# A change to a kernel

A Trainium2 kernel in Tile. Each change is traced through the code before it is run; then its result is given, and at the end why.

## The inputs

From the reference program:

~~~python
D_MODEL = 2048
BATCH = 1
SEQ = 512
DEPTH = 1
D_HGRN = D_MODEL // 2
HGRN_HEAD_DIM = 128
HGRN_HEADS = D_HGRN // HGRN_HEAD_DIM
D_CONV = D_MODEL - D_HGRN
D_MIX = D_HGRN + D_CONV
CONV_WIDTH = 3
CHUNK = 64
D_FF = -(-8 * D_MODEL // (3 * 256)) * 256
EPS = 1e-6
SPLIT_SIZES = (D_HGRN, D_HGRN, D_HGRN, D_HGRN, D_HGRN, D_CONV, D_CONV, D_CONV)
D_IN_PROJ = sum(SPLIT_SIZES)
SPLIT_OFFSETS = [int(o) for o in np.cumsum(SPLIT_SIZES)[:-1]]
kernel_name = "bidir_hgrn2_shortconv_hybrid"
_drawn_inputs = setup_inputs
def setup_inputs(seed: int = 0) -> dict:
    key = jax.random.key(seed)
    ks = jax.random.split(key, 12)
    f32 = jnp.float32
    nrm = lambda k, shape, fan_in: jax.random.normal(k, shape, f32) * (fan_in ** -0.5)
    return {
        "x": jax.random.normal(ks[0], (BATCH, SEQ, D_MODEL), f32),
        "attn_norm_w": 1.0 + 0.02 * jax.random.normal(ks[1], (DEPTH, D_MODEL), f32),
        "w_in": nrm(ks[2], (DEPTH, D_MODEL, D_IN_PROJ), D_MODEL),
        "lb_fwd": 0.1 * jax.random.normal(ks[3], (DEPTH, D_HGRN), f32),
        "lb_bwd": 0.1 * jax.random.normal(ks[4], (DEPTH, D_HGRN), f32),
        "hgrn_norm_w": 1.0 + 0.02 * jax.random.normal(ks[5], (DEPTH, D_HGRN), f32),
        "conv_w": nrm(ks[6], (DEPTH, CONV_WIDTH, D_CONV), CONV_WIDTH),
        "w_out": nrm(ks[7], (DEPTH, D_MIX, D_MODEL), D_MIX),
        "ffn_norm_w": 1.0 + 0.02 * jax.random.normal(ks[8], (DEPTH, D_MODEL), f32),
        "w_gate_up": nrm(ks[9], (DEPTH, D_MODEL, 2 * D_FF), D_MODEL),
        "w_down": nrm(ks[10], (DEPTH, D_FF, D_MODEL), D_FF),
        "final_norm_w": 1.0 + 0.02 * jax.random.normal(ks[11], (D_MODEL,), f32),
    }
def setup_inputs(seed=0):
    import zlib
    import numpy as np
    out = dict(_drawn_inputs(seed))
    spreads = {}
    factors = {'hgrn_norm_w': 7.588, 'ffn_norm_w': 4.744, 'final_norm_w': 2.903}
    for name, (base, spread) in spreads.items():
        noise = np.random.default_rng([zlib.crc32(name.encode()), seed]).standard_normal(out[name].shape)
        drawn = base * np.exp(spread * noise) if base else spread * noise
        out[name] = __import__('jax').numpy.asarray(drawn.astype(out[name].dtype))
    for name, factor in factors.items():
        out[name] = (out[name] * factor).astype(out[name].dtype)
    return out
~~~

## The kernel

This version passes the check below. Lines that stand in the diff are not repeated here, as marked.

~~~python
import math
from contextlib import ExitStack
import concourse.bass as bass
import concourse.tile as tile
from concourse import mybir
F32 = mybir.dt.float32
F32R = mybir.dt.float32r
I32 = mybir.dt.int32
AF = mybir.ActivationFunctionType
ALU = mybir.AluOpType
PSUM = bass.MemoryType.PSUM
DRAM = bass.MemoryType.DRAM
P = 128
T = 512
DM = 2048
KT = DM // P
NH = 8
NCV = 8
# ... lines 19 to 25 stand in the diff
    a = t[:]
    return bass.AP(a.tensor, a.offset + off, [list(a.ap[0])] + [list(d) for d in dims])
# ... lines 28 to 51 stand in the diff
        self.sm = c.tile([P, NSM], F32, name="sm")
# ... lines 53 to 148 stand in the diff
        ms = self.const.tile([P, 4], F32, tag="rs_ms", name=self.nm("ms"), bufs=2)
        nc.vector.tensor_scalar(out=ms[:, :g], in0=ps[:, :g], scalar1=1.0 / n, scalar2=EPS,
                                op0=ALU.mult, op1=ALU.add)
        rc = self.const.tile([P, 4], F32, tag="rs_rc", name=self.nm("rc"), bufs=2)
        nc.gpsimd.tensor_tensor(out=rc[:, :g], in0=ms[:, :g], in1=self.mhalf[:, :g], op=ALU.pow)
        diag = self.slot()
# ... lines 155 to 187 stand in the diff
                for g in range(4):
                    dims = [[2 * B, P // (2 * B)], [T + B, 2], [1, B]]
                    nc.tensor.matmul(ps[:, g * P:(g + 1) * P], kc[:, g * P:(g + 1) * P],
                                     vap(Qt, g * P, dims), start=True, stop=True)
# ... lines 192 to 198 stand in the diff
                    nc.tensor.matmul(ps[:, g * P:(g + 1) * P], Kt[:, d, g * P:(g + 1) * P],
                                     Qt[:, 1 - d, t * P:(t + 1) * P], start=True, stop=True)
                nc.scalar.copy(vap(A, P, [[1280, 2], [384, 2], [1, P]]),
# ... lines 202 to 208 stand in the diff
                        nc.tensor.matmul(ps[:, j * 256:(j + 1) * 256],
                                         Kt[:, d, s * P:(s + 1) * P],
                                         Qt[:, 1 - d, tq:tq + 256], start=True, stop=True)
                    nc.scalar.copy(A[:, 2 * d:2 * d + 2, tq:tq + 256],
                                   vap(ps, 0, [[256, 2], [1, 256]]))
# ... lines 214 to 308 stand in the diff
                                    scalar1=k.omlb[:, c:c + 1], scalar2=k.lb[:, c:c + 1],
# ... lines 310 to 426 stand in the diff
    c = np.ascontiguousarray
    cols = lambda v: np.asarray(v).reshape(-1, P).T
    x, w_in, w_out = np.asarray(x), np.asarray(w_in)[0], np.asarray(w_out)[0]
    wgu, wdn = np.asarray(w_gate_up)[0], np.asarray(w_down)[0]
    conv = np.asarray(conv_w)[0].reshape(3, 8, P).transpose(2, 1, 0).reshape(P, 24)
    small = np.concatenate([cols(attn_norm_w), cols(lb_fwd), cols(lb_bwd), cols(hgrn_norm_w), conv,
                            cols(ffn_norm_w), cols(final_norm_w)], axis=1)
    win = w_in.reshape(KT, P, 64, P)
    order = []
    for h in range(NH):
        order += [h, 8 + h, 16 + h, 32 + h]
# ... lines 438 to 444 stand in the diff
        "wi": c(wi),
        "wp": c(wp),
        "wo": c(w_out.reshape(KT, P, KT, P).transpose(2, 1, 0, 3).reshape(KT, P, DM)),
        "wg": c(wgu.reshape(KT, P, 2 * FT, P).transpose(2, 1, 0, 3).reshape(2 * FT, P, DM)),
        "wd": c(wdn.reshape(FT, P, KT, P).transpose(2, 1, 0, 3).reshape(KT, P, DFF)),
    }
def kernel(**inputs):
    import numpy as np
    import concourse.bacc as _bacc
    from concourse.bass_utils import run_bass_kernel_spmd as _run
    arrays = layout(**inputs)
    nc = _bacc.Bacc("TRN2", target_bir_lowering=False, num_devices=1)
    args = [nc.dram_tensor(n, a.shape, mybir.dt.from_np(a.dtype), kind="ExternalInput").ap()
            for n, a in arrays.items()]
    args.append(nc.dram_tensor("outT", (KT, P, T), F32, kind="ExternalOutput").ap())
    with tile.TileContext(nc) as tc:
        body(tc, *args)
    r = _run(nc, [arrays], core_ids=[0])
    got = r.results[0]["outT"]
    return np.ascontiguousarray(got.reshape(DM, T).T).reshape(1, T, DM)
~~~

## The check

Each version is built for the chip and then run in the instruction-level simulator with its race detector on. The run must end, and the outputs must be finite and agree with the reference within bounds. A version can fail by a data race, a semaphore race, a deadlock, NaN or inf, wrong values, a read of memory that it has not written, or a refusal by the build. The simulator fills memory that was never written with NaN and refuses most reads of bytes that still belong to an earlier tile. Tile gives a tile its slot at its first write; tiles of one tag take their slots in the order in which the code first writes them, while other ready work may be reordered; a deadlock over slots is found when the kernel is built. The race detector takes semaphore waits and drains, with what follows from them, as order. Queue order serves between TensorE's matmuls and transposes, except in the row-tile case below; on another engine it does not order a compute instruction's write after an earlier compute instruction's read, whatever the distance. It also counts as data races, when nothing orders them, two engines on one PSUM bank and 32-partition quadrant, reads included; two matmuls from different row tiles of one tiling mode into one bank and quadrant; and two Pool instructions in which different Q7 cores both read or both write the same 16 partitions, the cores being counted from each operand's start partition. A wait on an engine's compute instruction covers its earlier compute instructions. Most reads of SBUF or PSUM bytes last written under another tensor's name are refused, padding included.

## Change 1, to the kernel above

~~~diff
--- before.py
+++ after.py
@@ -19,7 +19,12 @@
 DFF = 5632
 FT = DFF // P
 EPS = 1e-6
-KBLOCKS = [7, 7, 7, 7, 6, 6, 4]
+KBLOCKS = [16, 16, 12]
+H = T // 2
+QW = 8 * P
+PRE = 4
+RAWB, HLB = 3, 4
+SPN, TPN, HPN = 41, 10, 18
 C_ATT, C_LBF, C_LBB, C_HN, C_CV, C_FFN, C_FIN = 0, 16, 24, 32, 40, 64, 80
 NSM = 96
 def vap(t, off, dims):
@@ -28,24 +33,21 @@
 class K:
     def __init__(self, ctx, tc):
         self.tc, self.nc, self.ctx = tc, tc.nc, ctx
-        pool = lambda *a, **k: ctx.enter_context(tc.tile_pool(*a, **k))
-        self.const = pool(name="const", bufs=1)
-        self.wp = pool(name="wp", bufs=2)
-        self.sp = pool(name="sp", bufs=60)
-        self.ps = pool(name="ps", bufs=4, space=PSUM)
-        self.dp = pool(name="dp", bufs=1, space=DRAM)
         self.n = 0
+        self.const = self.pool(ctx, "const", 1)
+        self.wp = self.pool(ctx, "wp", 3)
+        self.dp = self.pool(ctx, "dp", 1, DRAM)
+    def pool(self, ctx, name, bufs, space=None, **kw):
+        if space is not None:
+            kw["space"] = space
+        return ctx.enter_context(self.tc.tile_pool(name=name, bufs=bufs, **kw))
     def nm(self, s):
         self.n += 1
         return f"{s}_{self.n}"
-    def slot(self, dt=F32, shape=(P, T)):
-        return self.sp.tile(list(shape), dt, tag="s", name=self.nm("s"))
-    def gps(self):
-        return self.ps.tile([P, T], F32, tag="g", name=self.nm("g"), bufs=4)
-    def rps(self):
-        return self.ps.tile([P, T], F32, tag="r", name=self.nm("r"), bufs=3)
-    def mps(self):
-        return self.ps.tile([P, T], F32, tag="m", name=self.nm("m"), bufs=1)
+    def slot(self, dt=F32, pool=None):
+        return (pool or self.tp).tile([P, T], dt, tag="s", name=self.nm("s"))
+    def bank(self, tag):
+        return self.ps.tile([P, T], F32, tag=tag, name=self.nm(tag), bufs=self.banks[tag])
     def constants(self, small):
         nc = self.nc
         c = self.const
@@ -53,96 +55,103 @@
         nc.scalar.dma_start(out=self.sm, in_=small)
         self.ones = c.tile([P, P], F32, name="ones")
         nc.gpsimd.memset(self.ones, 1.0)
-        eq = []
+        self.ident = c.tile([P, P], F32, name="ident")
+        self.block_diag(self.ident, 1)
+        self.mhalf = c.tile([P, 4], F32, name="mhalf")
+        nc.vector.memset(self.mhalf, -0.5)
+    def block_diag(self, e, B):
+        nc = self.nc
+        n = P // B
+        nc.gpsimd.affine_select(e, self.ones, [[-B, n], [0, B]], ALU.is_ge, 0.0, 0, 1)
+        nc.gpsimd.affine_select(e, e, [[B, n], [0, B]], ALU.is_ge, 0.0, B - 1, -1)
+    def rec_constants(self, pool):
+        nc = self.nc
+        self.masks = []
+        prev = self.ident
         for lb in range(7):
-            B = 1 << lb
-            n = P // B
-            e = c.tile([P, P], F32, name=f"eq{B}")
-            pat = [[-B, n], [0, B]]
-            nc.gpsimd.affine_select(e, self.ones, pat, ALU.is_ge, 0.0, 0, 1)
-            pat = [[B, n], [0, B]]
-            nc.gpsimd.affine_select(e, e, pat, ALU.is_ge, 0.0, B - 1, -1)
-            eq.append(e)
-        eq.append(self.ones)
-        self.ident = eq[0]
-        self.masks = []
-        for lb in range(7):
-            m = c.tile([P, P], I32, name=f"mask{lb}")
-            nc.vector.tensor_tensor(out=m, in0=eq[lb + 1], in1=eq[lb], op=ALU.subtract)
+            if lb < 6:
+                e = pool.tile([P, P], F32, tag="eq", name=f"eq{lb}", bufs=2)
+                self.block_diag(e, 2 << lb)
+            else:
+                e = self.ones
+            m = pool.tile([P, P], I32, name=f"mask{lb}")
+            nc.vector.tensor_tensor(out=m, in0=e, in1=prev, op=ALU.subtract)
             self.masks.append(m)
-        self.mhalf = c.tile([P, 16], F32, name="mhalf")
-        nc.vector.memset(self.mhalf, -0.5)
-        d = c.tile([P, 16], F32, name="lb_d")
+            prev = e
+        d = pool.tile([P, 16], F32, name="lb_d")
         lb = self.sm[:, C_LBF:C_LBF + 16]
         nc.vector.tensor_tensor(out=d, in0=lb, in1=lb, op=ALU.subtract)
-        base = c.tile([P, 16], F32, name="lb_base")
+        base = pool.tile([P, 16], F32, name="lb_base")
         nc.vector.memset(base, math.e)
-        ex = c.tile([P, 16], F32, name="lb_e")
+        ex = pool.tile([P, 16], F32, name="lb_e")
         nc.gpsimd.tensor_tensor(out=ex, in0=base, in1=d, op=ALU.pow)
-        rs = c.tile([P, 16], F32, name="lb_r")
+        rs = pool.tile([P, 16], F32, name="lb_r")
         nc.vector.reciprocal(out=rs, in_=ex)
         nc.vector.tensor_tensor(out=ex, in0=ex, in1=rs, op=ALU.mult)
-        self.lb = c.tile([P, 16], F32, name="lb")
+        self.lb = pool.tile([P, 16], F32, name="lb")
         nc.vector.tensor_tensor(out=self.lb, in0=ex, in1=ex, op=ALU.subtract)
-        self.omlb = c.tile([P, 16], F32, name="omlb")
+        self.omlb = pool.tile([P, 16], F32, name="omlb")
         nc.vector.tensor_scalar(out=self.omlb, in0=self.lb, scalar1=-1.0, scalar2=1.0,
                                 op0=ALU.mult, op1=ALU.add)
-    def split(self, src, n, eng_hi=None):
-        nc = self.nc
-        hi = self.wp.tile([P, DM], F32R, tag="hi", name=self.nm("hi"))
-        lo = self.wp.tile([P, DM], F32R, tag="lo", name=self.nm("lo"))
-        nc.scalar.copy(hi[:, :n], src[:, :n])
-        nc.vector.tensor_tensor(out=lo[:, :n], in0=src[:, :n], in1=hi[:, :n].bitcast(F32),
-                                op=ALU.subtract)
+    def sub(self, out, a, b):
+        self.nc.vector.tensor_tensor(out=out, in0=a, in1=b, op=ALU.subtract)
+    def add(self, out, a, b):
+        self.nc.vector.tensor_tensor(out=out, in0=a, in1=b, op=ALU.add)
+    def mul(self, out, a, b):
+        self.nc.vector.tensor_tensor(out=out, in0=a, in1=b, op=ALU.mult)
+    def split(self, hi, lo, src):
+        self.nc.scalar.copy(hi, src)
+        self.sub(lo, src, hi.bitcast(F32))
+    def split_scaled(self, hi, lo, src, w):
+        self.nc.scalar.activation(hi, src, AF.Copy, scale=w)
+        self.nc.vector.scalar_tensor_tensor(out=lo, in0=src, scalar=w, in1=hi.bitcast(F32),
+                                            op0=ALU.mult, op1=ALU.subtract)
+    def hl(self, src, w=None, pool=None):
+        pool = pool or self.sp
+        hi, lo = self.slot(F32R, pool), self.slot(F32R, pool)
+        if w is None:
+            self.split(hi, lo, src)
+        else:
+            self.split_scaled(hi, lo, src, w)
         return hi, lo
-    def weights(self, dram, n=DM, pieces=1):
-        nc = self.nc
-        raw = self.wp.tile([P, DM], F32, tag="raw", name=self.nm("raw"))
-        hi = self.wp.tile([P, DM], F32R, tag="hi", name=self.nm("hi"))
-        lo = self.wp.tile([P, DM], F32R, tag="lo", name=self.nm("lo"))
+    def load(self, dram, n=DM, pieces=1):
+        raw = self.wp.tile([P, DM], F32, tag="raw", name=self.nm("raw"), bufs=RAWB)
         c = n // pieces
         for i in range(pieces):
             s = slice(i * c, (i + 1) * c)
-            nc.sync.dma_start(out=raw[:, s], in_=dram[:, s])
-            nc.scalar.copy(hi[:, s], raw[:, s])
-            nc.vector.tensor_tensor(out=lo[:, s], in0=raw[:, s], in1=hi[:, s].bitcast(F32),
-                                    op=ALU.subtract)
+            self.nc.sync.dma_start(out=raw[:, s], in_=dram[:, s])
+        return raw
+    def wsplit(self, src, n=QW, pieces=1):
+        hi = self.wp.tile([P, QW], F32R, tag="hi", name=self.nm("hi"), bufs=HLB)
+        lo = self.wp.tile([P, QW], F32R, tag="lo", name=self.nm("lo"), bufs=HLB)
+        c = n // pieces
+        for i in range(pieces):
+            s = slice(i * c, (i + 1) * c)
+            self.split(hi[:, s], lo[:, s], src[:, s])
         return hi, lo
-    def mm3(self, out, ahi, alo, bhi, blo, start, stop):
+    def weights(self, dram, n=DM, pieces=1):
+        raw = self.load(dram, n, pieces)
+        p = max(1, pieces * QW // n)
+        return [self.wsplit(raw[:, c:min(c + QW, n)], min(QW, n - c), p) for c in range(0, n, QW)]
+    def mm3(self, out, ahi, alo, bhi, blo, start, stop, **kw):
         mm = self.nc.tensor.matmul
-        mm(out, ahi, bhi, start=start, stop=False)
-        mm(out, ahi, blo, start=False, stop=False)
-        mm(out, alo, bhi, start=False, stop=stop)
-    def gemm(self, w, act, t0=0, tn=T, out=None):
-        hi, lo = w
-        ps = self.gps()
+        mm(out, ahi, bhi, start=start, stop=False, **kw)
+        mm(out, ahi, blo, start=False, stop=False, **kw)
+        mm(out, alo, bhi, start=False, stop=stop, **kw)
+    def gemm(self, ws, act, t0=0, tn=T):
+        ps = self.bank("g")
         n = len(act)
         for k in range(n):
-            s = slice(k * P, (k + 1) * P)
+            hi, lo = ws[k // 8]
+            s = slice((k % 8) * P, (k % 8 + 1) * P)
             ah, al = act[k]
             self.mm3(ps[:, :tn], hi[:, s], lo[:, s], ah[:, t0:t0 + tn], al[:, t0:t0 + tn],
                      k == 0, k == n - 1)
         return ps
-    def hl_scaled(self, src, w):
-        nc = self.nc
-        hi, lo = self.slot(F32R), self.slot(F32R)
-        nc.scalar.activation(hi, src, AF.Copy, scale=w)
-        nc.vector.scalar_tensor_tensor(out=lo, in0=src, scalar=w, in1=hi.bitcast(F32),
-                                       op0=ALU.mult, op1=ALU.subtract)
-        return hi, lo
-    def hl(self, src, pool=None):
-        nc = self.nc
-        if pool is None:
-            hi, lo = self.slot(F32R), self.slot(F32R)
-        else:
-            hi, lo = (pool.tile([P, T], F32R, tag="h", name=self.nm("h")) for _ in range(2))
-        nc.scalar.copy(hi, src)
-        nc.vector.tensor_tensor(out=lo, in0=src, in1=hi.bitcast(F32), op=ALU.subtract)
-        return hi, lo
     def rstd(self, sq, n, tn=T):
         nc = self.nc
         g = tn // P
-        ps = self.mps()
+        ps = self.bank("m")
         for i in range(g):
             nc.tensor.matmul(ps[:, i:i + 1], sq[:, i * P:(i + 1) * P], self.ones[:, 0:1],
                              start=True, stop=True)
@@ -155,33 +164,31 @@
         nc.vector.tensor_tensor(
             out=vap(diag, 0, [[P, g], [1, P]]), in0=vap(self.ident, 0, [[0, g], [1, P]]),
             in1=vap(rc, 0, [[1, g], [0, P]]), op=ALU.mult)
-        pb = self.mps()
+        pb = self.bank("m")
         nc.tensor.matmul(pb[:, :tn], self.ones, diag[:, :tn], start=True, stop=True)
         return rc, pb
-    def mul(self, out, a, b, eng=None):
-        (eng or self.nc.vector).tensor_tensor(out=out, in0=a, in1=b, op=ALU.mult)
-    def recurrence(self, h, q, Kt, T1, V):
+    def recurrence(self, q, Kt, T1, V, res):
         nc = self.nc
         rp = self.rp
         Qt = rp.tile([P, 2, T], F32, tag="Q", name=self.nm("Q"))
-        nc.vector.tensor_tensor(out=Qt[:, 0, :], in0=q, in1=T1[:, 1, :], op=ALU.mult)
-        nc.vector.tensor_tensor(out=Qt[:, 1, :], in0=q, in1=T1[:, 0, :], op=ALU.mult)
+        self.mul(Qt[:, 0, :], q, T1[:, 1, :])
+        self.mul(Qt[:, 1, :], q, T1[:, 0, :])
         A = rp.tile([P, 4, T], F32, tag="A", name=self.nm("A"))
         kd = self.slot()
-        nc.vector.tensor_tensor(out=kd, in0=Kt[:, 0, :], in1=Kt[:, 1, :], op=ALU.add)
+        self.add(kd, Kt[:, 0, :], Kt[:, 1, :])
         self.mul(kd, kd, q)
-        dc = self.mps()
+        dc = self.bank("m")
         for g in range(4):
             nc.tensor.matmul(dc[:, g:g + 1], kd[:, g * P:(g + 1) * P], self.ones[:, 0:1],
                              start=True, stop=True)
         Ad = vap(A, 0, [[T + P, 4], [1, P]])
-        nc.vector.tensor_tensor(out=Ad, in0=vap(self.ident, 0, [[0, 4], [1, P]]),
-                                in1=vap(dc, 0, [[1, 4], [0, P]]), op=ALU.mult)
+        self.mul(Ad, vap(self.ident, 0, [[0, 4], [1, P]]), vap(dc, 0, [[1, 4], [0, P]]))
+        yield
         Tl, n = T1, T
         for lb in range(9):
             B = 1 << lb
             if B < P:
-                ps = self.rps()
+                ps = self.bank("r")
                 kc = self.slot()
                 nc.scalar.copy(vap(kc, 0, [[2 * B, T // (2 * B)], [B, 2], [1, B]]),
                                vap(Kt, 0, [[2 * B, T // (2 * B)], [T + B, 2], [1, B]]))
@@ -192,7 +199,7 @@
                 nc.vector.copy_predicated(Ad, vap(self.masks[lb], 0, [[0, 4], [1, P]]),
                                           vap(ps, 0, [[P, 4], [1, P]]))
             elif B == P:
-                ps = self.rps()
+                ps = self.bank("r")
                 for g in range(4):
                     d = g % 2
                     t = g ^ 1
@@ -202,7 +209,7 @@
                                vap(ps, 0, [[256, 2], [128, 2], [1, P]]))
             else:
                 for d in range(2):
-                    ps = self.rps()
+                    ps = self.bank("r")
                     tq = 256 * (1 - d)
                     for j in range(2):
                         s = 2 * d + j
@@ -214,95 +221,155 @@
                 break
             np_ = T // (2 * B)
             kap = vap(Kt, 0, [[T + B, 2], [2 * B, np_], [1, B]])
-            nc.vector.tensor_tensor(out=kap, in0=kap, op=ALU.mult,
-                                    in1=vap(Tl, 1, [[n - 1, 2], [2, np_], [0, B]]))
+            self.mul(kap, kap, vap(Tl, 1, [[n - 1, 2], [2, np_], [0, B]]))
             qb = vap(Qt, 0, [[2 * B, np_], [1, B]])
-            nc.vector.tensor_tensor(out=qb, in0=qb, op=ALU.mult,
-                                    in1=vap(Tl, n + 1, [[2, np_], [0, B]]))
+            self.mul(qb, qb, vap(Tl, n + 1, [[2, np_], [0, B]]))
             qf = vap(Qt, T + B, [[2 * B, np_], [1, B]])
-            nc.vector.tensor_tensor(out=qf, in0=qf, op=ALU.mult,
-                                    in1=vap(Tl, 0, [[2, np_], [0, B]]))
+            self.mul(qf, qf, vap(Tl, 0, [[2, np_], [0, B]]))
             if B < P:
                 Tn = rp.tile([P, 2, n // 2], F32, tag=f"T{n // 2}", name=self.nm("T"))
-                nc.vector.tensor_tensor(out=Tn, in0=vap(Tl, 0, [[n, 2], [2, n // 2]]),
-                                        in1=vap(Tl, 1, [[n, 2], [2, n // 2]]), op=ALU.mult)
+                self.mul(Tn, vap(Tl, 0, [[n, 2], [2, n // 2]]), vap(Tl, 1, [[n, 2], [2, n // 2]]))
                 Tl, n = Tn, n // 2
-        po = self.rps()
+            yield
+        po = self.bank("r")
         for s in range(4):
             nc.tensor.matmul(po, V[s], A[:, s, :], start=(s == 0), stop=(s == 3))
-        return po
+        res.append(po)
+        yield
 def body(tc, xT, small, wi, wp, wo, wg, wd, out):
     with ExitStack() as ctx:
         k = K(ctx, tc)
-        main(k, xT, small, wi, wp, wo, wg, wd, out)
-def main(k, xT, small, wi, wp, wo, wg, wd, out):
+        k.constants(small)
+        k.sp = k.pool(ctx, "sp", SPN)
+        k.tp = k.pool(ctx, "tp", TPN)
+        k.ps = k.pool(ctx, "ps", 1, PSUM)
+        k.banks = {"g": 4, "r": 3, "m": 1}
+        x1d = k.dp.tile([KT, P, T], F32, name="x1d")
+        xnd = k.dp.tile([KT, P, H], F32, name="xnd")
+        md = k.dp.tile([KT, P, T], F32, name="md")
+        hd = k.dp.tile([FT, P, T], F32, name="hd")
+        mhl = mixer(k, ctx, xT, wi, wp, md)
+        xn, forms, pre = out_proj(k, xT, mhl, wo, x1d, xnd, wg)
+        gate_up(k, xn, forms, pre, wg, hd)
+        down(k, hd, x1d, wd, out)
+def mixer(k, ctx, xT, wi, wp, md):
     nc = k.nc
-    k.constants(small)
+    rctx = ExitStack()
+    k.rp = k.pool(rctx, "rp", 1)
+    k.rec_constants(k.rp)
     sm = k.sm
-    col = lambda c: sm[:, c:c + 1]
+    col = lambda i: sm[:, i:i + 1]
     hT = []
     ssum = k.slot()
-    wfirst = []
-    raw0 = [k.wp.tile([P, DM], F32, tag="raw", name=k.nm("raw")) for _ in range(1)]
+    raw = [k.wp.tile([P, DM], F32, tag="raw", name=k.nm("raw"), bufs=RAWB) for _ in range(2)]
+    w0 = []
     for kt in range(KT):
         xs = k.slot()
         nc.sync.dma_start(out=xs, in_=xT[kt])
-        if kt < 4:
-            nc.sync.dma_start(out=raw0[0][:, kt * T:(kt + 1) * T],
-                              in_=wi[0, 0, :, kt * T:(kt + 1) * T])
-        hT.append(k.hl_scaled(xs, col(C_ATT + kt)))
+        if kt % 2 == 0:
+            j = kt // 2
+            s = slice((j % 4) * T, (j % 4 + 1) * T)
+            nc.sync.dma_start(out=raw[j // 4][:, s], in_=wi[0, j // 4, :, s])
+        hT.append(k.hl(xs, col(C_ATT + kt)))
+        if kt % 2 == 0:
+            if kt % 4 == 0:
+                w0.append([k.wp.tile([P, QW], F32R, tag=t, name=k.nm(t), bufs=HLB) for t in ("hi", "lo")])
+            d = slice((j % 2) * T, (j % 2 + 1) * T)
+            k.split(w0[-1][0][:, d], w0[-1][1][:, d], raw[j // 4][:, s])
         if kt == 0:
             nc.gpsimd.tensor_tensor(out=ssum, in0=xs, in1=xs, op=ALU.mult)
         else:
             sq = k.slot()
             nc.scalar.activation(sq, xs, AF.Square)
             nc.gpsimd.tensor_tensor(out=ssum, in0=ssum, in1=sq, op=ALU.add)
-        if kt < 4:
-            if kt == 0:
-                w0h = k.wp.tile([P, DM], F32R, tag="hi", name=k.nm("hi"))
-                w0l = k.wp.tile([P, DM], F32R, tag="lo", name=k.nm("lo"))
-            s = slice(kt * T, (kt + 1) * T)
-            nc.scalar.copy(w0h[:, s], raw0[0][:, s])
-            nc.vector.tensor_tensor(out=w0l[:, s], in0=raw0[0][:, s], in1=w0h[:, s].bitcast(F32),
-                                    op=ALU.subtract)
-    rcol, rps = k.rstd(ssum, DM)
-    R = k.slot()
-    nc.scalar.copy(R, rps)
-    V = []
-    for g in range(2):
-        pss = [k.gps() for _ in range(4)]
-        for c in range(4):
-            w = (w0h, w0l) if (g == 0 and c == 0) else k.weights(wi[g, c])
-            for kk in range(4):
-                kt = 4 * c + kk
-                bh, bl = w[0][:, kk * T:(kk + 1) * T], w[1][:, kk * T:(kk + 1) * T]
-                for t in range(4):
-                    s = slice(t * P, (t + 1) * P)
-                    k.mm3(pss[t], hT[kt][0][:, s], hT[kt][1][:, s], bh, bl, kt == 0, kt == KT - 1)
+    RS = []
+    def values(g, w, first):
         vs = []
+        if first:
+            pss = [k.bank("g") for _ in range(4)]
+            order = [(kt, t) for kt in range(KT) for t in range(4)]
+        else:
+            two = [k.bank("g") for _ in range(2)]
+            pss = [two[t // 2] for t in range(4)]
+            order = [(kt, t) for t in range(4) for kt in range(KT)]
+        for kt, t in order:
+            hi, lo = w[kt // 4]
+            e = slice((kt % 4) * 256, (kt % 4 + 1) * 256)
+            s = slice(t * P, (t + 1) * P)
+            o = 0 if first else (t % 2) * 256
+            k.mm3(pss[t][:, o:o + 256], hT[kt][0][:, s], hT[kt][1][:, s], hi[:, e], lo[:, e],
+                  kt == 0, kt == KT - 1)
+        if first:
+            rcol, rps = k.rstd(ssum, DM)
+            R = k.slot(pool=k.sp)
+            nc.scalar.copy(R, rps)
+            rk = k.rp.tile([P, 4], F32, name="rk")
+            nc.vector.tensor_copy(out=rk, in_=rcol)
+            RS.extend([rk, R])
         for t in range(4):
-            v = k.slot()
-            nc.vector.tensor_scalar_mul(out=v, in0=pss[t], scalar1=rcol[:, t:t + 1])
+            o = 0 if first else (t % 2) * 256
+            v = k.rp.tile([P, 256], F32, tag="v", name=k.nm("v"), bufs=8)
+            nc.scalar.activation(v, pss[t][:, o:o + 256], AF.Copy, scale=RS[0][:, t:t + 1])
             vs.append(v)
-        V.append(vs)
-    mixed = []
-    def proj(i):
+        return vs
+    def proj(i, pool=None):
         ps = k.gemm(k.weights(wp[i]), hT)
-        z = k.slot()
-        k.mul(z, ps, R)
+        z = k.slot(pool=pool)
+        k.mul(z, ps, RS[1])
         return z
-    rctx = ExitStack()
-    k.rp = rctx.enter_context(k.tc.tile_pool(name="rp", bufs=1))
+    mixed = {}
+    mhl = []
+    def again(i):
+        if i in mixed:
+            m = mixed[i]
+        else:
+            m = k.slot()
+            nc.sync.dma_start(out=m, in_=md[i])
+        return k.hl(m, pool=k.hp if i < 9 else None)
+    def keep(i, m):
+        if i >= KT - 3:
+            mixed[i] = m
+        else:
+            nc.scalar.dma_start(out=md[i], in_=m)
+    def head_tail(h, po, gt):
+        o = k.slot()
+        nc.scalar.copy(o, po)
+        sq = k.slot()
+        nc.scalar.activation(sq, o, AF.Square)
+        _, pb = k.rstd(sq, P)
+        k.mul(o, o, pb)
+        m = o
+        nc.vector.scalar_tensor_tensor(out=m, in0=o, scalar=col(C_HN + h), in1=gt,
+                                       op0=ALU.mult, op1=ALU.mult)
+        keep(h, m)
+    pending = []
+    def advance(n):
+        while pending and n > 0:
+            gen = pending[0]
+            if next(gen, "end") == "end":
+                pending.pop(0)
+            n -= 1
+    def head_rest(h, q, Kt, T1, vs, gt):
+        res = []
+        yield from k.recurrence(q, Kt, T1, vs, res)
+        head_tail(h, res[0], gt)
+        yield
+    V = values(0, w0, True)
     for h in range(NH):
-        q = proj(4 * h)
+        hh = (h % 2) * P
+        vs = [v[:, hh:hh + P] for v in V]
+        q = proj(4 * h, k.sp)
         s = k.slot()
         nc.scalar.activation(s, q, AF.Sigmoid)
         k.mul(q, q, s)
+        advance(3)
         Kt = k.rp.tile([P, 2, T], F32, tag="K", name=k.nm("K"))
         T1 = k.rp.tile([P, 2, T], F32, tag="T512", name=k.nm("T1"))
         for d in range(2):
             z = proj(4 * h + 1 + d)
             c = d * 8 + h
+            if d == 0:
+                advance(100)
             nc.scalar.activation(T1[:, d, :], z, AF.Sigmoid)
             nc.scalar.activation(Kt[:, d, :], z, AF.Sigmoid, scale=-1.0)
             nc.vector.tensor_scalar(out=T1[:, d, :], in0=T1[:, d, :],
@@ -310,117 +377,225 @@
                                     op0=ALU.mult, op1=ALU.add)
             nc.vector.tensor_scalar_mul(out=Kt[:, d, :], in0=Kt[:, d, :],
                                         scalar1=k.omlb[:, c:c + 1])
-        gt = proj(4 * h + 3)
+        gt = proj(4 * h + 3, k.sp)
         s = k.slot()
         nc.scalar.activation(s, gt, AF.Sigmoid)
         k.mul(gt, gt, s)
-        hh = (h % 4) * P
-        po = k.recurrence(h, q, Kt, T1, [v[:, hh:hh + P] for v in V[h // 4]])
-        o = k.slot()
-        nc.scalar.copy(o, po)
-        sq = k.slot()
-        nc.scalar.activation(sq, o, AF.Square)
-        _, pb = k.rstd(sq, P)
-        k.mul(o, o, pb)
-        m = k.slot()
-        nc.vector.scalar_tensor_tensor(out=m, in0=o, scalar=col(C_HN + h), in1=gt,
-                                       op0=ALU.mult, op1=ALU.mult)
-        mixed.append(m)
-    for c in range(NCV):
-        b = proj(32 + 3 * c)
-        cg = proj(32 + 3 * c + 1)
-        hc = proj(32 + 3 * c + 2)
-        u = k.rp.tile([P, T + 2], F32, tag="u", name=k.nm("u"), bufs=2)
+        pending.append(head_rest(h, q, Kt, T1, vs, gt))
+        advance(3)
+        if h % 2 == 1 and h < NH - 1:
+            V = values((h + 1) // 2, [x for j in range(2) for x in k.weights(wi[(h + 1) // 2, j])], False)
+            advance(4)
+    for j in range(NCV):
+        b = proj(32 + 3 * j)
+        advance(3)
+        cg = proj(32 + 3 * j + 1)
+        advance(3)
+        hc = proj(32 + 3 * j + 2)
+        advance(3)
+        u = k.const.tile([P, T + 2], F32, tag="u", name=k.nm("u"), bufs=1)
         nc.vector.memset(u[:, 0:1], 0.0)
         nc.vector.memset(u[:, T + 1:T + 2], 0.0)
         k.mul(u[:, 1:T + 1], cg, hc)
-        w = [col(C_CV + 3 * c + j) for j in range(3)]
-        y = k.slot()
+        w = [col(C_CV + 3 * j + i) for i in range(3)]
+        y = k.slot(pool=k.sp if 8 + j >= KT - 3 else None)
         nc.vector.tensor_scalar_mul(out=y, in0=u[:, 0:T], scalar1=w[0])
-        for j in (1, 2):
-            nc.vector.scalar_tensor_tensor(out=y, in0=u[:, j:T + j], scalar=w[j], in1=y,
+        for i in (1, 2):
+            nc.vector.scalar_tensor_tensor(out=y, in0=u[:, i:T + i], scalar=w[i], in1=y,
                                            op0=ALU.mult, op1=ALU.add)
         k.mul(y, y, b)
-        mixed.append(y)
-    rctx.close()
-    hp = k.ctx.enter_context(k.tc.tile_pool(name="hp", bufs=14, reuse_waits="tile"))
-    mhl = [k.hl(m) for m in mixed]
-    x1d = k.dp.tile([KT, P, T], F32, name="x1d")
-    h2 = []
-    ssum = k.slot()
-    for e in range(KT):
-        w = k.weights(wo[e])
-        xs = k.slot()
-        nc.sync.dma_start(out=xs, in_=xT[e])
-        ps = k.gemm(w, mhl)
-        x1 = k.slot()
-        nc.vector.tensor_tensor(out=x1, in0=ps, in1=xs, op=ALU.add)
-        nc.scalar.dma_start(out=x1d[e], in_=x1)
-        h2.append(k.hl_scaled(x1, col(C_FFN + e)))
-        if e == 0:
-            nc.scalar.activation(ssum, x1, AF.Square)
-        else:
-            sq = k.slot()
-            nc.scalar.activation(sq, x1, AF.Square)
-            nc.vector.tensor_tensor(out=ssum, in0=ssum, in1=sq, op=ALU.add)
-    _, rps = k.rstd(ssum, DM)
-    R2 = k.slot()
-    nc.scalar.copy(R2, rps)
+        keep(8 + j, y)
+        if j == 1:
+            advance(100)
+            rctx.close()
+            k.hp = k.pool(ctx, "hp", HPN, reuse_waits="tile")
+        if j >= 1:
+            while len(mhl) < min(9, 2 * j):
+                mhl.append(again(len(mhl)))
+    while len(mhl) < KT:
+        mhl.append(again(len(mhl)))
+    return mhl
+def norm_rows(k, ssum):
+    _, pb = k.rstd(ssum, DM, H)
+    R = k.slot()
+    k.nc.scalar.copy(R[:, :H], pb[:, :H])
+    return R[:, :H]
+def out_proj(k, xT, mhl, wo, x1d, xnd, wg):
+    nc = k.nc
+    xn = []
+    F = {}
+    pre = {}
+    def form(name, j, src, pool=None):
+        f = k.slot(F32R, pool or k.sp)
+        k.split(f[:, :H], f[:, H:], src)
+        F[name, j] = (f[:, :H], f[:, H:])
+    def scale(h, R):
+        for kt in [j + 8 * i for j in range(8) for i in range(2)]:
+            x = xn[h][kt]
+            nc.vector.scalar_tensor_tensor(out=x, in0=x, scalar=k.sm[:, C_FFN + kt:C_FFN + kt + 1],
+                                           in1=R, op0=ALU.mult, op1=ALU.mult)
+            yield kt, x
+    for h in range(2):
+        ts = slice(h * H, (h + 1) * H)
+        pairs = [k.slot(pool=k.sp) for _ in range(8)]
+        xn.append([pairs[kt % 8][:, (kt // 8) * H:(kt // 8 + 1) * H] for kt in range(KT)])
+        ssum = k.slot()[:, :H]
+        for e in range(KT):
+            ws = k.weights(wo[e])
+            xs = k.slot()[:, :H]
+            nc.sync.dma_start(out=xs, in_=xT[e, :, ts])
+            ps = k.gemm(ws, mhl, h * H, H)
+            x1 = xn[h][e]
+            k.add(x1, ps[:, :H], xs)
+            nc.scalar.dma_start(out=x1d[e, :, ts], in_=x1)
+            if e == 0:
+                nc.scalar.activation(ssum, x1, AF.Square)
+            else:
+                sq = k.slot()[:, :H]
+                nc.scalar.activation(sq, x1, AF.Square)
+                k.add(ssum, ssum, sq)
+        if h == 0:
+            for kt, x in scale(0, norm_rows(k, ssum)):
+                nc.scalar.dma_start(out=xnd[kt], in_=x)
+                form(("b11", "b21")[kt // 8], kt % 8, x)
+    for f in range(2):
+        pre[f] = first_products(k, F, wg, f)
+    R = norm_rows(k, ssum)
+    for kt, x in scale(1, R):
+        if kt >= 8:
+            j = kt - 8
+            n = 0
+            tmp = k.slot()
+            t1, t2 = tmp[:, :H], tmp[:, H:]
+            old = k.slot()
+            b12, b22, b11, b21 = xn[1][j], xn[1][kt], old[:, :H], old[:, H:]
+            nc.sync.dma_start(out=b11, in_=xnd[j])
+            nc.sync.dma_start(out=b21, in_=xnd[kt])
+            pl = k.hp if j < 3 else None
+            p3 = k.hp if j < 4 else None
+            k.sub(t1, b12, b11)
+            form("t1", j, t1, p3)
+            k.sub(t2, b22, t1)
+            form("t2", j, t2, p3)
+            form("b22", j, b22, p3)
+            k.sub(b12, b22, b12)
+            form("t3", j, b12, pl)
+            k.sub(b21, b21, t2)
+            form("t4", j, b21, pl)
+            if j % 2 == 1 and len(pre) < PRE:
+                pre[len(pre)] = first_products(k, F, wg, len(pre))
+    return xn, F, pre
+def product(k, ps, w, F, name, start, stop):
+    for j in range(8):
+        s = slice(j * P, (j + 1) * P)
+        bh, bl = F[name, j]
+        k.mm3(ps[:, :H], w[0][:, s], w[1][:, s], bh, bl, start and j == 0, stop and j == 7,
+              skip_group_check=True)
+def first_products(k, F, wg, f):
+    raw = k.load(wg[f])
+    w11 = k.wsplit(raw[:, :QW])
+    w12 = k.wsplit(raw[:, QW:])
+    a = k.bank("r")
+    product(k, a, w11, F, "b11", True, False)
+    keep = k.slot()
+    k.nc.scalar.copy(keep[:, :H], a[:, :H])
+    product(k, a, w12, F, "b21", False, True)
+    k.nc.scalar.copy(keep[:, H:], a[:, :H])
+    return keep
+def gate_up(k, xn, F, pre, wg, hd):
+    nc = k.nc
+    for f in range(FT):
+        r1 = k.load(wg[f])
+        r2 = k.load(wg[FT + f])
+        a11, a12, a21, a22 = r1[:, :QW], r1[:, QW:], r2[:, :QW], r2[:, QW:]
+        b, d = k.bank("g"), k.bank("g")
+        S = k.wp.tile([P, QW], F32, tag="S", name=k.nm("S"), bufs=2)
+        cc = k.slot()
+        c1, c5 = cc[:, :H], cc[:, H:]
+        if f in pre:
+            c1, g1 = pre[f][:, :H], pre[f][:, H:]
+        else:
+            a = k.bank("r")
+            w = k.wsplit(a11)
+            product(k, a, w, F, "b11", True, False)
+            nc.scalar.copy(c1, a[:, :H])
+        k.add(S, a21, a22)
+        w = k.wsplit(S)
+        product(k, d, w, F, "t1", True, False)
+        nc.scalar.copy(c5, d[:, :H])
+        if f not in pre:
+            w = k.wsplit(a12)
+            product(k, a, w, F, "b21", False, True)
+            g1 = a[:, :H]
+        k.sub(S, S, a11)
+        w = k.wsplit(S)
+        product(k, b, w, F, "t2", True, False)
+        e = k.slot()
+        k.add(e[:, :H], c1, b[:, :H])
+        k.sub(a21, a11, a21)
+        w = k.wsplit(a21)
+        product(k, b, w, F, "t3", False, False)
+        k.add(e[:, H:], c1, b[:, :H])
+        k.sub(S, a12, S)
+        w = k.wsplit(S)
+        product(k, d, w, F, "b22", False, True)
+        w = k.wsplit(a22)
+        product(k, b, w, F, "t4", False, True)
+        s = k.slot()
+        u = k.slot()
+        nc.scalar.activation(s[:, :H], g1, AF.Sigmoid)
+        k.mul(s[:, :H], s[:, :H], g1)
+        g2 = e[:, :H]
+        k.add(g2, g2, d[:, :H])
+        nc.scalar.activation(s[:, H:], g2, AF.Sigmoid)
+        k.mul(s[:, H:], s[:, H:], g2)
+        k.add(u[:, H:], e[:, H:], c5)
+        k.add(u[:, :H], c1, b[:, :H])
+        k.mul(u, u, s)
+        nc.scalar.dma_start(out=hd[f], in_=u)
+def down(k, hd, x1d, wd, out):
+    nc = k.nc
     acc = []
+    f0 = 0
+    for nb in KBLOCKS:
+        hid = []
+        for i in range(nb):
+            t = k.slot()
+            nc.sync.dma_start(out=t, in_=hd[f0 + i])
+            hid.append(k.hl(t, pool=k.hp if i < 9 else None))
+        w = [wd[d, :, f0 * P:(f0 + nb) * P] for d in range(KT)]
+        if f0 + nb == FT:
+            for h in range(2):
+                last(k, w, nb, hid, acc, out, h)
+        else:
+            for d in range(KT):
+                if f0 == 0:
+                    t = k.slot()
+                    nc.sync.dma_start(out=t, in_=x1d[d])
+                    acc.append(t)
+                ps = k.gemm(k.weights(w[d], nb * P), hid)
+                k.add(acc[d], acc[d], ps)
+        f0 += nb
+def last(k, w, nb, hid, acc, out, h):
+    nc = k.nc
+    ts = slice(h * H, (h + 1) * H)
+    ssum = k.slot()[:, :H]
     for d in range(KT):
-        a = k.slot()
-        nc.sync.dma_start(out=a, in_=x1d[d])
-        acc.append(a)
-    f0 = 0
-    for nb in KBLOCKS[:]:
-        last = f0 + nb == FT
-        hid = []
-        for f in range(f0, f0 + nb):
-            g = k.gemm(k.weights(wg[f]), h2)
-            u = k.gemm(k.weights(wg[FT + f]), h2)
-            gs = k.slot()
-            k.mul(gs, g, R2)
-            sg = k.slot()
-            nc.scalar.activation(sg, gs, AF.Sigmoid)
-            k.mul(gs, gs, sg)
-            us = k.slot()
-            k.mul(us, u, R2)
-            k.mul(us, us, gs)
-            hid.append(k.hl(us, hp))
-        dw = wd[:, :, f0 * P:(f0 + nb) * P]
-        if not last:
-            for d in range(KT):
-                ps = k.gemm(k.weights(dw[d], nb * P), hid)
-                nc.vector.tensor_tensor(out=acc[d], in0=acc[d], in1=ps, op=ALU.add)
-        else:
-            final(k, dw, nb, hid, acc, out)
-        f0 += nb
-def final(k, dw, nb, hid, acc, out):
-    nc = k.nc
-    HN = T // 2
-    for hf in range(2):
-        t0 = hf * HN
-        ts = slice(t0, t0 + HN)
-        ssum = k.slot()
-        for d in range(KT):
-            ps = k.gemm(k.weights(dw[d], nb * P), hid, t0, HN)
-            nc.vector.tensor_tensor(out=acc[d][:, ts], in0=acc[d][:, ts], in1=ps[:, :HN], op=ALU.add)
-            if d == 0:
-                nc.scalar.activation(ssum[:, :HN], acc[d][:, ts], AF.Square)
-            else:
-                sq = k.slot()
-                nc.scalar.activation(sq[:, :HN], acc[d][:, ts], AF.Square)
-                nc.vector.tensor_tensor(out=ssum[:, :HN], in0=ssum[:, :HN], in1=sq[:, :HN], op=ALU.add)
-        _, pb = k.rstd(ssum, DM, HN)
-        R = k.slot()
-        nc.scalar.copy(R[:, :HN], pb[:, :HN])
-        for d in range(KT):
-            o = k.slot()
-            nc.vector.scalar_tensor_tensor(out=o[:, :HN], in0=acc[d][:, ts],
-                                           scalar=k.sm[:, C_FIN + d:C_FIN + d + 1],
-                                           in1=R[:, :HN], op0=ALU.mult, op1=ALU.mult)
-            eng = nc.sync if d % 2 else nc.scalar
-            eng.dma_start(out=out[d, :, ts], in_=o[:, :HN])
+        ps = k.gemm(k.weights(w[d], nb * P), hid, h * H, H)
+        a = acc[d][:, ts]
+        k.add(a, a, ps[:, :H])
+        if d == 0:
+            nc.scalar.activation(ssum, a, AF.Square)
+        else:
+            sq = k.slot()[:, :H]
+            nc.scalar.activation(sq, a, AF.Square)
+            k.add(ssum, ssum, sq)
+        nc.scalar.activation(a, a, AF.Copy, scale=k.sm[:, C_FIN + d:C_FIN + d + 1])
+    _, pb = k.rstd(ssum, DM, H)
+    for d in range(KT):
+        a = acc[d][:, ts]
+        k.mul(a, a, pb[:, :H])
+        (nc.sync if d % 2 else nc.scalar).dma_start(out=out[d, :, ts], in_=a)
 def layout(x, attn_norm_w, w_in, lb_fwd, lb_bwd, hgrn_norm_w, conv_w, w_out, ffn_norm_w,
            w_gate_up, w_down, final_norm_w):
     import numpy as np
@@ -438,7 +613,7 @@
     for j in range(NCV):
         order += [40 + j, 48 + j, 56 + j]
     wp = win[:, :, order, :].transpose(2, 1, 0, 3).reshape(56, P, DM)
-    wi = w_in[:, 3072:4096].reshape(4, 4, P, 2, T).transpose(3, 0, 2, 1, 4).reshape(2, 4, P, DM)
+    wi = w_in[:, 3072:4096].reshape(2, 8, P, 4, 256).transpose(3, 0, 2, 1, 4).reshape(4, 2, P, DM)
     return {
         "xT": c(x[0].T).reshape(KT, P, T),
         "small": c(small),
~~~

### Trace

1. The diff, in order.
   - Constants: `KBLOCKS = [16, 16, 12]`, `HLB = 4`, `SPN, TPN, HPN = 41, 10, 18`.
   - Pools: `sp` (60 slots) becomes `sp` 41, `tp` 10 and later `hp` 18. `slot()` now defaults to `tp`, `hl()` to `sp`. PSUM tags g/r/m are 4/3/1.
   - `rec_constants`: masks built in `rp`, tag `eq` with 2 buffers.
   - Weights: `raw` of 2048 columns, `hi`/`lo` of 1024 columns, 4 buffers each.
   - `recurrence` becomes a generator.
   - `mixer`: values per head pair, heads deferred through `pending`, results through DRAM `md`.
   - `out_proj`, `gate_up`: token halves, Winograd forms `t1..t4`, partial PSUM reads.
   - `down`, `last`: hidden tiles from `hd`, 16 accumulators.
   - `layout`: `wi` becomes (4, 2, P, DM).

2. Does SBUF fit while `rp` is open?
   - const: 384 + 512 + 512 + 32 + 64 + 64 + 2080 = 3648 (`u` padded).
   - wp: raw 24576, hi 16384, lo 16384, S 8192 = 65536.
   - sp 83968; tp 20480.
   - rp: eq 1024, masks 3584, six small tiles 384, rk 32, v 8192, Q 4096, A 8192, K 4096, T512 4096, T256 down to T4 4064 = 37760.
   - The total is 211392. The Trainium skill puts the usable space at about 208 KiB, so about 1400 bytes remain. `hp` needs 36864 after `rctx.close()`, which is less than `rp`. PSUM is 4+3+1 = 8 banks. It fits.

3. Does the new `wi` match its readers? `reshape(2, 8, P, 4, 256).transpose(3, 0, 2, 1, 4)` makes `wi[g, j]` eight k-tiles of 256 columns. In the first pass chunk j (512 columns) goes to `w0[j // 2]` at `(j%2)*T`; the reader takes `w[kt // 4]` at `(kt % 4) * 256`. For kt=6, j=3: `w0[1]`, offset 512; the reader takes w[1], offset 512. Head 5 takes group 2, `hh` = 128. The indices agree, and the four live `hi`/`lo` pairs equal `HLB`.

4. Do two value groups in one bank disturb each other? With `first` false, the order is t outer, kt inner, so t=0 finishes columns 0:256 before t=1's `start` at 256. The Trainium skill's PSUM page says that the first-matmul flag clears bits over the bank, not data. The finished half survives.

5. Deferred heads: can head h overwrite `K` or `T512` (one buffer) while head h-1 still reads them? The tiles are named before `advance(100)`, but their first writes, `nc.scalar.activation(T1[:, d, :], ...)`, follow it at d == 0. Slots go at first write, so head h-1 is finished in code order. `v` has 8 buffers: four old for the pending head, four new. `pending` holds one generator at a time. In code order `sp` here holds 32 + R + gt of h-1 + q of h = 35, below 41.

6. Who writes `md` before `again` reads it? By `advance(100)` at j=1 head 7 is complete, and then `again(0)` and `again(1)` read heads 0 and 1. `again(8)` runs at j=5, after `keep(8, y)` at j=0. Items 13 to 15 stay in `mixed`, with `y` in `sp`. The nine pairs in `hp` take 18 slots. The seven later pairs in `sp` come after the last `proj`, when `hT` has had its last reader. Ordered, and enough slots.

7. `out_proj` slots. After half 0, `sp` holds mhl 14 + pairs 8 + forms 16 = 38. In the second scale, `hp` takes 3×5 + 3 = 18. `sp` at j=7 holds 16 + one remaining pair + 2 + 4×5 = 39. `tp` holds four `keep` tiles, R, `tmp`, `old` = 7. In `gate_up`, 4 keeps plus cc, e, s, u = 8. All are within 41, 18 and 10.

8. Is the Winograd algebra right? T1 = b12-b11, T2 = b22-T1, T3 = b22-b12, and `t4` = b21-T2, the negative of the usual form. S runs a21+a22, then minus a11, then a12 minus that; `a21` becomes a11-a21 after its only other use.
   - b accumulates S2·T2, S3·T3, a22·t4, giving `c1 + b` as U2, U3 and then the up half 0.
   - d accumulates S1·T1, then S4·b22, so g2 = U2 + d and the second up half = U3 + c5.
   - The signs are consistent. Later products use `start` False on bits already set, and the skill allows a synchronised read of a partial sum. The values hold.

9. `down`: which pool holds the accumulators? At f0 == 0 the loop over 16 values of d runs `t = k.slot()`, `nc.sync.dma_start(out=t, in_=x1d[d])`, `acc.append(t)`. `slot` is `(pool or self.tp).tile(... tag="s" ...)`, with no pool given, so each takes one of `TPN` = 10 slots. Nothing printed reassigns `k.tp` after `body` sets it.

10. First trips: d=0 takes a `tp` slot, and `k.add(acc[0], acc[0], ps)` uses it. The second block (f0=16) adds to `acc[0]` again, and the third runs `last`, which reads `acc[d][:, ts]` for h=0 and h=1 and finally sends it out by DMA. So acc[0] is released only after the last half. At d=9 ten accumulators hold all ten slots, assuming every earlier `tp` tile is gone. At d=10 the load of `acc[10]` needs an eleventh.

11. Could anything free a slot first? The other `tp` tiles of the first block (16 `t` loads for `hid`, the `gate_up` tiles) come earlier and are all released by then. Accumulators 0 to 9 wait on block-2 adds; the block-2 `hid` loads also take tag "s" of `tp`, first written in code order after acc[10] to acc[15]. So acc[10] waits for the release of acc[0], which waits for `last`, which needs tiles behind acc[10] in the same tag. The cycle is closed, whatever the reordering.

12. `last` would also need `ssum`, `sq` and `diag` from `tp` beside 16 accumulators; this only deepens the shortage. Its column scaling before the row factor commutes and is harmless.

13. Weighing: space, PSUM use, DRAM round trips and algebra close. The 16 long-lived accumulators in a 10-slot tag fail on every schedule, and the build meets that while allotting slots, before any run. The forecast is a slot deadlock.

Verdict before the run: it deadlocks (chance of passing: 4 in 100).

### Result

The version deadlocked.

~~~text
DeadlockException: Deadlock detected!
Tile s_2448_19144 (needed by I-19145, InstDMACopy from kernel.py::574) is waiting for a slot of tag 's' of pool 'tp' (bufs=10); all of that tag's slots are held by s_2378_18524, s_2385_18586, s_2392_18648, s_2399_18710, s_2406_18772, s_2413_18834, s_2420_18896, s_2427_18958, s_2434_19020, s_2441_19082.
Tile g_2482_19404 (needed by I-19405, InstMatmult from kernel.py::138) is waiting for a slot of tag 'g' of pool 'ps' (bufs=4); all of that tag's slots are held by g_2454_19156, g_2461_19218, g_2468_19280, g_2475_19342.
Tile hi_2539_19614 (needed by I-19616, InstTensorCopy from kernel.py::103) is waiting for a slot of tag 'hi' of pool 'wp' (bufs=4); all of that tag's slots are held by hi_2478_19396, hi_2480_19400, hi_2485_19458, hi_2487_19462.
Tile raw_2556_19792 (needed by I-19793, InstDMACopy from kernel.py::122) is waiting for a slot of tag 'raw' of pool 'wp' (bufs=3); all of that tag's slots are held by raw_2538_19612, raw_2544_19672, raw_2550_19732.
If the tiles on a line above must be live at the same time, raise bufs= for their tag or give some of them another tag.
  line 635, in kernel: with tile.TileContext(nc) as tc:
~~~

## Trying a fix

Steps 9 to 11 found this. The DMA for `s_2448_19144` is the load of `acc[10]`; the ten named holders, `s_2378_18524` to `s_2441_19082`, are `acc[0]` to `acc[9]`, filling `tp` (bufs=10). The `g`, `hi` and `raw` lines are work queued behind it. `sp` has room.

~~~diff
--- before.py
+++ after.py
@@ -571,5 +571,5 @@
             for d in range(KT):
                 if f0 == 0:
-                    t = k.slot()
+                    t = k.slot(pool=k.sp)
                     nc.sync.dma_start(out=t, in_=x1d[d])
                     acc.append(t)
~~~

In `down`, `sp` then holds 16 accumulators and 7 pairs of `hid`, 30 of 41 slots. The next block's 14 tiles take the 11 spare slots and wait only for first-block products, which need nothing behind them. `tp` keeps the loads, `ssum`, `sq` and `diag`, all short-lived. No space is added. The remaining risk is a race or a wrong value in code that was never simulated, because the build stopped first; the traced indices and algebra agree. Chance of passing: 87 in 100.

The patched version passed the check.

The pass confirms that the accumulators' pool was the fault and that no second one stood behind it in the simulator; the patched version was not run on a chip. The patch cures the fault. It gives up only 16 slots of `sp`, so part of the second block's `hid` waits for the first block's. Taking the accumulators from `hp` (18 slots) and all of `hid` from `sp` would be another way, untested.

## Why change 1 failed

The deciding rule is Tile's: tiles of one tag get their slots in the order of their first writes, so a tile can never be served when it waits for slots that are freed only by code that itself needs that tile or later tiles of the tag. The code's lifetimes supply the rest. Before the change, `slot()` drew on one `sp` pool of 60, which covered accumulators and temporaries together.

On a chip. The build stops while the instructions are being ordered, so no program exists and nothing reaches a chip.

The trace in hindsight. Steps 9 to 11 decided it and hold: 16 accumulators against `TPN = 10`, released only in `last`. The run bears out step 10's assumption that the earlier `tp` tiles are gone.

Recounting gives the same figures: 211392 bytes against about 208 KiB, 39 of 41 slots in `sp` at j=7, 18 in `hp`, and 8 in `tp` during `gate_up`. The patched version passes with the parts that steps 2 to 8 examined unchanged, which settles the doubts on space, `md`, the forms and the shared bank for the simulator only. Step 12 names extra demand on `tp` from `last`; in the patched version the accumulators no longer sit there, so that shortage is absent.

To carry over. When a change splits one slot pool into a long-lived and a short-lived one with a default, check at every call that omits the pool how many tiles a loop keeps and where the last use of each lies, add the other tiles of that tag that must be live beside them, and compare the sum with the default pool's `bufs`.
